# A change to a kernel

A Trainium2 kernel in Tile for eight cores. Each change is traced through the code before it is run; then its result is given, and at the end why.

## The inputs

From the reference program:

~~~python
D_MODEL = 1024
BATCH = 1
SEQ = 1024
DEPTH = 1
CHUNK = 64
D_MIX = D_MODEL
GDN_HEADS = 4
GDN_HEAD_DIM = 128
GDN_WIDTH = GDN_HEADS * GDN_HEAD_DIM
SC_WIDTH = D_MIX - GDN_WIDTH
SC_GROUPS = 8
GDN_CONV = 4
SC_CONV = 3
D_FF = -(-8 * D_MODEL // (3 * 256)) * 256
RMS_EPS = 1e-6
L2_EPS = 1e-6
Q_OFF = 0
K_OFF = GDN_WIDTH
V_OFF = 2 * GDN_WIDTH
Z_OFF = 3 * GDN_WIDTH
A_OFF = 4 * GDN_WIDTH
BETA_OFF = A_OFF + GDN_HEADS
SCB_OFF = BETA_OFF + GDN_HEADS
SCC_OFF = SCB_OFF + SC_WIDTH
SCH_OFF = SCC_OFF + SC_WIDTH
D_IN = SCH_OFF + SC_WIDTH
kernel_name = "hybrid_gdn_shortconv_adaln_block"
_drawn_inputs = setup_float32
def setup_float32(seed: int = 0) -> dict:
    key = jax.random.key(0)
    ks = jax.random.split(key, 20)
    f32 = jnp.float32
    nrm = lambda k, shape, scale: jax.random.normal(k, shape, f32) * scale
    dt = jnp.exp(jax.random.uniform(ks[8], (DEPTH, GDN_HEADS), f32, math.log(1e-3), math.log(1e-1)))
    return {
        "x": nrm(ks[0], (BATCH, SEQ, D_MODEL), 1.0),
        "c": nrm(ks[1], (BATCH, D_MODEL), 1.0),
        "w_ada": nrm(ks[2], (DEPTH, D_MODEL, 6 * D_MODEL), 0.5 * D_MODEL ** -0.5),
        "b_ada": nrm(ks[3], (DEPTH, 6 * D_MODEL), 0.02),
        "norm1_w": 1.0 + nrm(ks[4], (DEPTH, D_MODEL), 0.02),
        "w_in": nrm(ks[5], (DEPTH, D_MODEL, D_IN), D_MODEL ** -0.5),
        "conv_qkv_w": nrm(ks[6], (DEPTH, GDN_CONV, 3 * GDN_WIDTH), GDN_CONV ** -0.5),
        "A_log": jnp.log(jax.random.uniform(ks[7], (DEPTH, GDN_HEADS), f32, 1.0, 16.0)),
        "dt_bias": dt + jnp.log(-jnp.expm1(-dt)),
        "gdn_norm_w": 1.0 + nrm(ks[9], (DEPTH, GDN_HEAD_DIM), 0.02),
        "conv_short_w": nrm(ks[10], (DEPTH, SC_CONV, SC_WIDTH), SC_CONV ** -0.5),
        "w_out": nrm(ks[11], (DEPTH, D_MIX, D_MODEL), D_MIX ** -0.5),
        "norm2_w": 1.0 + nrm(ks[12], (DEPTH, D_MODEL), 0.02),
        "w_gate": nrm(ks[13], (DEPTH, D_MODEL, D_FF), D_MODEL ** -0.5),
        "w_up": nrm(ks[14], (DEPTH, D_MODEL, D_FF), D_MODEL ** -0.5),
        "w_down": nrm(ks[15], (DEPTH, D_FF, D_MODEL), D_FF ** -0.5),
        "norm_f_w": 1.0 + nrm(ks[16], (D_MODEL,), 0.02),
    }
def setup_float32(seed=0):
    import zlib
    import numpy as np
    out = dict(_drawn_inputs(seed))
    spreads = {}
    factors = {'norm1_w': 5.691, 'gdn_norm_w': 64.0, 'norm2_w': 53.549, 'norm_f_w': 8.744}
    for name, (base, spread) in spreads.items():
        noise = np.random.default_rng([zlib.crc32(name.encode()), seed]).standard_normal(out[name].shape)
        drawn = base * np.exp(spread * noise) if base else spread * noise
        out[name] = __import__('jax').numpy.asarray(drawn.astype(out[name].dtype))
    for name, factor in factors.items():
        out[name] = (out[name] * factor).astype(out[name].dtype)
    return out
def setup_inputs():
    return {k: jnp.asarray(v).astype(jnp.bfloat16) for k, v in setup_float32(0).items()}
~~~

## The kernel

This version passes the check below.

~~~python
import contextlib
import numpy as np
import ml_dtypes
import concourse.bass as bass
from concourse import mybir
from concourse.replica_groups import get_cc_xor_peer_info
ACT = mybir.ActivationFunctionType
ALU = mybir.AluOpType
AX = mybir.AxisListType
BF = mybir.dt.bfloat16
F32 = mybir.dt.float32
P = 128
LEVELS = (1, 2, 4, 8, 16, 32, 64)
def input_shard_spec():
    eight = ("core_a", "core_b", "hbm")
    return {"w_ada": (None, eight, None), "c": (None, eight),
            "w_gate": (None, None, "hbm"), "w_up": (None, None, "hbm"), "w_down": (None, "hbm", None)}
def _constants():
    i = np.arange(P)
    r, c = i[:, None], i[None, :]
    upper = (r <= c).astype(np.float32)
    mats = [
        (r == c).astype(np.float32),
        upper,
        -upper,
        np.where(c >= r, 0.0, -1e30),
        np.where(r > c, 0.0, -1e30),
    ]
    for s in LEVELS:
        same = (r // (2 * s)) == (c // (2 * s))
        mats.append((same & (r % (2 * s) >= s) & (c % (2 * s) < s)).astype(np.float32))
    return np.concatenate(mats, axis=1).astype(ml_dtypes.bfloat16)
def kernel(tc, ins, outs):
    E_ = mybir.EngineType
    with tc.manual_schedule(engines={E_.PE, E_.Activation, E_.DVE, E_.Pool, E_.SP}):
        _body(tc, ins, outs)
def _body(tc, ins, outs):
    nc = tc.nc
    V, S, G, T = nc.vector, nc.scalar, nc.gpsimd, nc.tensor
    groups = [list(range(8))]
    with tc.sbuf_pool(name="sb", bufs=1) as sb, tc.sbuf_pool(name="wst", bufs=1) as wst, \
            tc.psum_pool(name="ps", bufs=1) as pp:
        def ps(shape, dt=F32):
            return pp.tile(shape, dt, name="g", tag="g", bufs=4)
        def bank(tag, shape, dt=F32):
            return pp.tile(shape, dt, name=tag, tag=tag, bufs=1)
        bulk = []
        def dep(d, prev):
            tc.add_manual_dep(
                d.ins, prev.ins.name,
                mybir.DependencyInfo(mybir.DependencyClass.Sync, mybir.DependencyReason.DATA),
                reason="bounded DMA queue",
            )
        def load(out, in_, depth=3):
            d = nc.sync.dma_start(out=out, in_=in_)
            if len(bulk) >= depth:
                dep(d, bulk[-depth])
            bulk.append(d)
            return d
        const_np = _constants()
        ncm = const_np.shape[1]
        cdram = nc.inline_tensor(const_np, name="cmats")
        cm = sb.tile([P, ncm], BF, name="cm")
        wa = sb.tile([P, 2048], BF, name="wa", tag="oall")
        ccol = sb.tile([P, 1], BF, name="ccol")
        nc.sync.dma_start(out=ccol[:], in_=ins["c"][0, :].rearrange("(p o) -> p o", o=1))
        nc.sync.dma_start(out=wa[:], in_=ins["w_ada"][0, :, 0:2048])
        S.dma_start(out=cm[:, 0:P], in_=cdram[:, 0:P])
        row = lambda ap: ap.rearrange("(r f) -> r f", f=P)
        parc = sb.tile([48, P], BF, name="parc")
        G.dma_start(out=parc[:], in_=row(ins["conv_qkv_w"][0].rearrange("j n -> (j n)")))
        par = sb.tile([P, P], BF, name="par")
        V.memset(par[:], 0.0)
        S.dma_start(out=par[0:48, :], in_=row(ins["b_ada"][0]))
        G.dma_start(out=par[48:56, :], in_=row(ins["norm1_w"][0]))
        S.preload_act_table_set("natural_log_exp_and_others")
        pid = nc.sync.partition_id()
        xt = sb.tile([P, 1024], BF, name="xt")
        nc.sync.dma_start(out=xt[:], in_=ins["x"][0, bass.ds(pid * P, P), :])
        xh = sb.tile([4, 1024], BF, name="xh")
        nc.sync.dma_start(out=xh[:], in_=ins["x"][0, bass.ds(((pid + 7) & 7) * P + 124, 4), :])
        parb = sb.tile([P, P], BF, name="parb")
        V.memset(parb[:], 0.0)
        G.dma_start(out=parb[56:64, :], in_=row(ins["norm2_w"][0]))
        G.dma_start(out=parb[112:124, :], in_=row(ins["conv_short_w"][0].rearrange("j n -> (j n)")))
        G.dma_start(out=parb[124:125, :], in_=ins["gdn_norm_w"][0:1, :])
        dta = sb.tile([P, 8], BF, name="dta")
        G.dma_start(out=dta[:, 0:4], in_=ins["dt_bias"][0:1, :].to_broadcast([P, 4]))
        G.dma_start(out=dta[:, 4:8], in_=ins["A_log"][0:1, :].to_broadcast([P, 4]))
        mask_dram = nc.inline_tensor(
            np.array([[0.0]] + [[1.0]] * 7, dtype=np.float32), name="hmask")
        hm = sb.tile([P, 1], F32, name="hm")
        win = ins["w_in"][0].rearrange("(k p) n -> p k n", p=P)
        wab = sb.tile([P, 8, 8], BF, name="wab")
        def wtile():
            return wst.tile([P, 8, 512], BF, name="win", tag="win", bufs=9)
        def load_win(c0, depth=3):
            t = wtile()
            load(t[:, 0:4, :], win[:, 0:4, c0:c0 + 512], depth)
            load(t[:, 4:8, :], win[:, 4:8, c0:c0 + 512], depth)
            return t
        ones = sb.tile([P, P], BF, name="ones")
        V.memset(ones[:], 1.0)
        nones = sb.tile([P, P], BF, name="nones")
        V.memset(nones[:], -1.0)
        o128 = sb.tile([P, P], BF, name="o128")
        V.memset(o128[:], 1.0 / 128)
        o1024 = sb.tile([P, P], BF, name="o1024")
        V.memset(o1024[:], 1.0 / 1024)
        ceps = sb.tile([P, P], BF, name="ceps")
        V.memset(ceps[:], 2.0 ** -13)
        eps6 = sb.tile([P, 1], F32, name="eps6")
        V.memset(eps6[:], 1e-6)
        epsq = sb.tile([P, 1], F32, name="epsq")
        V.memset(epsq[:], 128e-12)
        mhalf = sb.tile([P, 4], F32, name="mhalf")
        V.memset(mhalf[:], -0.5)
        Q = sb.tile([P, 6, 2, 2, P], BF, name="Q", tag="big6")
        V.memset(Q[:], 0.0)
        Sl = sb.tile([P, 8, 64], BF, name="Sl")
        V.memset(Sl[:, 0, :], 0.0)
        def bc_h(m, n=4):
            return m.unsqueeze(1).to_broadcast([P, n, P])
        dump = bank("q1", [P, 4, P])
        def warm(n, dump=dump):
            for _ in range(n):
                T.matmul(dump[:], ones[:], bc_h(nones[:]), start=True, stop=True, skip_group_check=True)
        warm(7)
        ident = cm[:, 0:P]
        Um = cm[:, P:2 * P]
        nU = cm[:, 2 * P:3 * P]
        maskT = cm[:, 3 * P:4 * P]
        maskS = cm[:, 4 * P:5 * P]
        lvl = {s: cm[:, (5 + i) * P:(6 + i) * P] for i, s in enumerate(LEVELS)}
        ce = sb.tile([P, 1], F32, name="ce")
        S.activation(ce[:], ccol[:], ACT.Exp, scale=-1.0)
        V.tensor_scalar(ce[:], ce[:], 1.0, None, ALU.add)
        V.reciprocal(ce[:], ce[:])
        cact = sb.tile([P, 1], BF, name="cact")
        V.tensor_tensor(cact[:], ccol[:], ce[:], ALU.mult)
        al1 = sb.tile([P, 8, 16], F32, name="al1")
        al2 = sb.tile([P, 8, 32], F32, name="al2")
        rx = sb.tile([P, 8, 192], BF, name="rx")
        Sx = sb.tile([P, 8, 64], BF, name="Sx")
        stack = contextlib.ExitStack()
        cc = stack.enter_context(tc.collective(
            replica_groups=groups, shared_outs=[al1[:], al2[:], rx[:], Sx[:]], sems=4))
        def ada_send(pa, n, al, sem):
            st = sb.tile([P, n], F32, name=f"ms{n}")
            cp = V.tensor_copy(st[:], pa[:])
            inc = cc.remote_dma_broadcast_einops(al[:], st[:], remote_sem=cc.sems[sem], repeat="R p f -> S p R f")
            return cp, inc
        def a2a(dst, src, sem):
            inc = cc.remote_dma_broadcast_einops(dst, src, remote_sem=cc.sems[sem], rearrange="R P S F -> S P R F")
            cc.wait_inc(cc.sems[sem], inc, acquire=[dst])
        pc_ = ps([P, 48], BF)
        T.transpose(pc_[:], parc[:], cm[0:48, 0:48])
        tap = sb.tile([P, 48], F32, name="tap")
        V.tensor_scalar(tap[:], pc_[:], 0.5, None, ALU.mult)
        dgq = sb.tile([P, 3, 16, P], BF, name="dgq", tag="big12")
        dgs = sb.tile([P, 12, P], BF, name="dgs")
        def diag(gi, j, i, eng=V):
            c = j * 12 + gi * 4 + i
            if eng is S:
                S.activation(dgq[:, gi, j * 4 + i, :], ident, ACT.Copy, scale=tap[:, c:c + 1])
            else:
                eng.tensor_scalar(dgq[:, gi, j * 4 + i, :], ident, tap[:, c:c + 1], None, ALU.mult)
        for i in range(4):
            diag(1, 0, i)
        for i in range(2):
            diag(1, 1, i, S)
        diag(1, 3, 0, G)
        pa1 = ps([P, 16])
        for j in range(16):
            T.matmul(pa1[:, j:j + 1], wa[:, j * P:(j + 1) * P], cact[:], start=True, stop=True)
        cp1, inc1 = ada_send(pa1, 16, al1, 0)
        pp_ = ps([P, P], BF)
        T.transpose(pp_[:], par[:], ident)
        parT = sb.tile([P, P], F32, name="parT")
        S.activation(parT[:], pp_[:], ACT.Copy)
        w_k = wtile()
        for k in (0, 2, 4, 6):
            d = nc.sync.dma_start(out=w_k[:, k:k + 2, :], in_=win[:, k:k + 2, 512:1024])
            if k == 2:
                nc.sync.dma_start(out=hm[:], in_=mask_dram[bass.ds(pid, 1), :].to_broadcast([P, 1]))
                nc.sync.dma_start(out=wab[:], in_=win[:, :, 2048:2056])
            if k > 2:
                dep(d, cp1)
                bulk.append(d)
        load(cm[:, P:ncm], cdram[:, P:ncm])
        w_v = load_win(1024)
        w_q = load_win(0)
        w_z = load_win(1536)
        w_sc = load_win(2056 + 512)
        w_sh = load_win(2056 + 1024, 2)
        wa2 = wtile()[:].rearrange("p k n -> p (k n)")
        for hf in range(2):
            load(wa2[:, 2048 * hf:2048 * hf + 2048], ins["w_ada"][0, :, 2048 + 2048 * hf:4096 + 2048 * hf], 2)
        w_sb = load_win(2056, 2)
        nf = sb.tile([P, 1024], BF, name="nf")
        wo = [wtile(), wtile()]
        woutv = ins["w_out"][0].rearrange("(k p) n -> p k n", p=P)
        def load_wo(kh, after):
            for hf in range(2):
                d = load(wo[hf][:, 4 * kh:4 * kh + 4, :], woutv[:, 4 * kh:4 * kh + 4, hf * 512:(hf + 1) * 512], 2)
                if hf == 0:
                    dep(d, after)
        scr = sb.tile([P, 1024], BF, name="scr")
        ssx = sb.tile([P, 4], F32, name="ssx")
        scrh = sb.tile([4, 1024], BF, name="scrh")
        rsx = sb.tile([P, 2], F32, name="rsx")
        for i, (src, dst, n) in enumerate(((xt, scr, P), (xh, scrh, 4))):
            V.scalar_tensor_tensor(dst[:, 0:512], src[:, 0:512], 1.0, src[:, 0:512], ALU.mult, ALU.mult,
                                   accum_out=ssx[0:n, 2 * i:2 * i + 1])
            S.activation(dst[:, 512:1024], src[:, 512:1024], ACT.Square, accum_out=ssx[0:n, 2 * i + 1:2 * i + 2])
        for i in range(2, 4):
            diag(1, 1, i, S)
        for i in range(1, 4):
            diag(1, 3, i, G)
        xn = sb.tile([P, 1024], BF, name="xn", tag="n2")
        for i, n in ((0, P), (1, 4)):
            r = rsx[0:n, i:i + 1]
            V.tensor_scalar(r, ssx[0:n, 2 * i + 1:2 * i + 2], 1.0 / 1024, 1e-6, ALU.mult, ALU.add)
            S.activation(r, ssx[0:n, 2 * i:2 * i + 1], ACT.Ln, scale=1.0 / 1024, bias=r)
            S.activation(r, r, ACT.Exp, scale=-0.5)
        cc.wait_inc(cc.sems[0], inc1, acquire=[al1[:]])
        mod1 = sb.tile([P, 16], F32, name="mod1")
        V.tensor_reduce(out=mod1[:], in_=al1[:].rearrange("p r f -> p f r"), op=ALU.add, axis=AX.X)
        V.tensor_scalar(xn[:, 0:640], xt[:, 0:640], rsx[:, 0:1], None, ALU.mult)
        S.activation(xn[:, 640:1024], xt[:, 640:1024], ACT.Copy, scale=rsx[:, 0:1])
        V.tensor_tensor(mod1[:], mod1[:], parT[:, 0:16], ALU.add)
        G1 = sb.tile([P, 8], F32, name="G1")
        V.scalar_tensor_tensor(G1[:], mod1[:, 8:16], 1.0, parT[:, 48:56], ALU.add, ALU.mult)
        nea = sb.tile([P, 4], F32, name="nea")
        S.activation(nea[:], dta[:, 4:8], ACT.Exp)
        V.tensor_scalar(xh[:], xh[:], rsx[0:4, 1:2], hm[0:4, :], ALU.mult, ALU.mult)
        warm(1)
        shm = sb.tile([P, 8], F32, name="shm")
        V.tensor_scalar(shm[:], mod1[:, 0:8], hm[:], None, ALU.mult)
        warm(3)
        pt = [ps([P, 4, P], BF) for _ in range(2)]
        for k in range(8):
            T.transpose(pt[k // 4][:, k % 4, :], xn[:, k * P:(k + 1) * P], ident)
        pth = ps([P, 8, 4], BF)
        for k in range(8):
            T.transpose(pth[:, k, :], xh[:, k * P:(k + 1) * P], cm[0:4, 0:4])
        warm(3)
        for j in range(4):
            for i in range(4):
                diag(2, j, i, G)
        pb_ = bank("i1", [P, P], BF)
        T.transpose(pb_[:], parb[:], ident)
        parB = sb.tile([P, P], F32, name="parB")
        hT = sb.tile([P, 8, 132], BF, name="hT")
        hh_ = sb.tile([P, 8, 4], F32, name="hh_")
        def hmain(k):
            if k < 4 or k == 7:
                V.tensor_scalar(hT[:, k, 4:132], pt[k // 4][:, k % 4, :], G1[:, k:k + 1], mod1[:, k:k + 1], ALU.mult, ALU.add)
            else:
                S.activation(hT[:, k, 4:132], pt[1][:, k - 4, :], ACT.Identity, scale=G1[:, k:k + 1], bias=mod1[:, k:k + 1])
        for k in (0, 4, 1, 5, 2, 6):
            hmain(k)
        V.tensor_tensor(hh_[:], pth[:], G1[:].unsqueeze(2).to_broadcast([P, 8, 4]), ALU.mult)
        hmain(3)
        V.tensor_tensor(hT[:, :, 0:4], hh_[:], shm[:].unsqueeze(2).to_broadcast([P, 8, 4]), ALU.add)
        hmain(7)
        for i in range(4):
            diag(1, 2, i)
        xT = sb.tile([P, 8, P], BF, name="xT")
        S.activation(parB[:], pb_[:], ACT.Copy)
        KO = (0, 4, 1, 5, 2, 6, 3, 7)
        def run(gen):
            for _ in gen:
                pass
        def g_mm(dst, w, i, halo):
            for n, k in enumerate(KO):
                T.matmul(dst, w[:, k, i * P:(i + 1) * P], hT[:, k, 0 if halo else 4:132], start=n == 0, stop=n == 7)
                if n == 3:
                    yield
        def g_proj_halo(w, o, e0=S, e1=V):
            for pr in range(2):
                t = ps([P, 2, 132])
                for i in range(2):
                    yield from g_mm(t[:, i, :], w, 2 * pr + i, True)
                    if i == 0:
                        yield
                if (e0, e1)[pr] is S:
                    S.activation(o[:, 2 * pr:2 * pr + 2, :], t[:], ACT.Copy)
                else:
                    V.tensor_copy(o[:, 2 * pr:2 * pr + 2, :], t[:])
                yield
        def g_proj_plain(w, t):
            for i in range(4):
                yield from g_mm(t[:, i, :], w, i, False)
                yield
        def conv_mm(t, psb, gi, i, ti):
            for j in range(4):
                T.matmul(t[:, ti, :], dgq[:, gi, j * 4 + i, :], psb[:, i, 1 + j:129 + j], start=j == 0, stop=j == 3)
        tht = [sb.tile([P, 4, P], F32, name=f"tht{i}") for i in range(2)]
        nth = [0]
        def silu2(o, t, n, scale):
            th = tht[nth[0] % 2]
            nth[0] += 1
            S.activation(th[:, 0:n, :], t, ACT.Tanh, scale=scale)
            V.scalar_tensor_tensor(o, th[:, 0:n, :], 1.0, t, ALU.add, ALU.mult)
        def g_conv_silu(psb, gi, o):
            for g in range(2):
                t = ps([P, 2, P])
                for i in range(2):
                    conv_mm(t, psb, gi, 2 * g + i, i)
                    yield
                silu2(o[:, 2 * g:2 * g + 2, :], t[:], 2, 1.0)
        pab = bank("q0", [P, 8])
        for n, k in enumerate(KO):
            T.matmul(pab[:], hT[:, k, 4:132], wab[:, k, :], start=n == 0, stop=n == 7)
        ga = sb.tile([P, 4], F32, name="ga")
        V.tensor_tensor(ga[:], pab[:, 0:4], dta[:, 0:4], ALU.add)
        be = sb.tile([P, 4], F32, name="be")
        gm = sb.tile([P, 4], F32, name="gm")
        V.scalar_tensor_tensor(gm[:], ga[:], -1.0, ga[:], ALU.mult, ALU.max)
        S.activation(be[:], pab[:, 4:8], ACT.Exp, scale=-1.0)
        S.activation(gm[:], gm[:], ACT.Exp, scale=-1.0)
        S.activation(gm[:], gm[:], ACT.Ln, bias=1.0)
        S.preload_act_table_set("exp_and_others")
        V.scalar_tensor_tensor(gm[:], ga[:], 0.0, gm[:], ALU.max, ALU.add)
        gf = sb.tile([P, 4], F32, name="gf")
        V.scalar_tensor_tensor(gf[:], gm[:], -1.0, nea[:], ALU.mult, ALU.mult)
        ghl = sb.tile([P, 2, 4], BF, name="ghl")
        V.tensor_copy(ghl[:, 0, :], gf[:])
        V.tensor_tensor(ghl[:, 1, :], gf[:], ghl[:, 0, :], ALU.subtract)
        gU = sb.tile([P, 2, 4, P], BF, name="gU")
        pk = sb.tile([P, 4, 132], BF, name="pk")
        beta = sb.tile([P, 4], F32, name="beta")
        nbe = sb.tile([P, 4], F32, name="nbe")
        diag(0, 1, 0, S)
        gk = g_proj_halo(w_k, pk, V, S)
        V.tensor_scalar(be[:], be[:], 1.0, None, ALU.add)
        for _ in range(4):
            next(gk)
        V.reciprocal(beta[:], be[:])
        V.tensor_tensor(gU[:, 0], bc_h(Um), ghl[:, 0, :].unsqueeze(2).to_broadcast([P, 4, P]), ALU.mult)
        V.tensor_scalar(nbe[:], be[:], -1.0, None, ALU.mult)
        V.tensor_tensor(gU[:, 1], bc_h(Um), ghl[:, 1, :].unsqueeze(2).to_broadcast([P, 4, P]), ALU.mult)
        run(gk)
        gb = [ghl[:, i, :].unsqueeze(2).to_broadcast([P, 4, P]) for i in range(2)]
        E = sb.tile([P, 4, P], BF, name="E")
        ET = sb.tile([P, 4, P], BF, name="ET")
        egcb = sb.tile([P, 4, P], BF, name="egcb")
        egct = sb.tile([P, 4], F32, name="egct")
        eglc = sb.tile([P, 4], F32, name="eglc")
        kT = sb.tile([P, 4, P], BF, name="kT")
        ksq = sb.tile([P, 4, P], BF, name="ksq")
        tk = []
        vT = sb.tile([P, 4, P], BF, name="vT")
        pv = sb.tile([P, 4, 132], BF, name="pv")
        gv = g_proj_halo(w_v, pv)
        def step(gen, n):
            for _ in range(n):
                next(gen, None)
        for g in range(2):
            t = ps([P, 2, P])
            for i in range(2):
                conv_mm(t, pk, 1, 2 * g + i, i)
            hs = slice(2 * g, 2 * g + 2)
            silu2(kT[:, hs, :], t[:], 2, 1.0)
            V.tensor_tensor(ksq[:, hs, :], kT[:, hs, :], kT[:, hs, :], ALU.mult)
            if g == 0:
                step(gv, 2)
        pgc = bank("q1", [P, 4])
        T.matmul(pgc[:], Um, ghl[:, 0, :], start=True, stop=False)
        T.matmul(pgc[:], Um, ghl[:, 1, :], start=False, stop=True)
        gc = sb.tile([P, 2, 4], F32, name="gc")
        S.activation(gc[:, 0, :], pgc[:], ACT.Copy)
        S.activation(gc[:, 1, :], pgc[:], ACT.Copy, scale=-1.0)
        S.activation(egct[:], pgc[:], ACT.Exp)
        pD = bank("i0", [P, 4, P])
        T.matmul(pD[:], nones[:], gU[:, 0], start=True, stop=False)
        T.matmul(pD[:], nones[:], gU[:, 1], start=False, stop=False)
        T.matmul(pD[:], ident, bc_h(maskS), start=False, stop=True)
        for h in range(4):
            S.activation(E[:, h, :], pD[:, h, :], ACT.Exp, bias=gc[:, 0, h:h + 1])
        step(gv, 2)
        nar = sb.tile([P, 4], F32, name="nar")
        s1 = sb.tile([P, 4], F32, name="s1")
        rec = sb.tile([P, 4], F32, name="rec")
        X = sb.tile([P, 4, P], BF, name="X")
        Xm = sb.tile([P, 7, 4, P], BF, name="Xm", tag="act7")
        pG = []
        for g in range(2):
            t = ps([P, 2, P])
            for hh in range(2):
                h = 2 * g + hh
                T.matmul(t[:, hh, :], kT[:, h, :], kT[:, h, :], start=True, stop=True)
            pG.append(t)
        pss = bank("i1", [P, 4])
        for h in range(4):
            T.matmul(pss[:, h:h + 1], ksq[:, h, :], ones[:, 0:1], start=True, stop=True)
        TW = [sb.tile([P, 2, 2, P], BF, name=f"TW{g}") for g in range(2)]
        V.scalar_tensor_tensor(rec[:], pss[:], 1e-6, nbe[:], ALU.add, ALU.mult)
        V.tensor_scalar(s1[:], pss[:], 1e-6, None, ALU.add)
        V.reciprocal(nar[:], rec[:])
        for h in range(4):
            V.scalar_tensor_tensor(X[:, h, :], pG[h // 2][:, h % 2, :], nar[:, h:h + 1], E[:, h, :], ALU.mult, ALU.mult)
        for g in range(2):
            hs = slice(2 * g, 2 * g + 2)
            V.tensor_tensor(Xm[:, 0, hs], X[:, hs], bc_h(lvl[1], 2), ALU.mult)
            G.tensor_tensor(Xm[:, 1, hs], X[:, hs], bc_h(lvl[2], 2), ALU.mult)
        for g in range(2):
            V.tensor_tensor(TW[g][:, 0], Xm[:, 0, 2 * g:2 * g + 2], bc_h(ident, 2), ALU.add)
        ktok = sb.tile([P, 4, P], BF, name="ktok")
        nkw = sb.tile([P, 4, P], BF, name="nkw")
        kd = sb.tile([P, 4, P], BF, name="kd")
        narE = sb.tile([P, 4], F32, name="narE")
        br = sb.tile([P, 4], F32, name="br")
        eglI = sb.tile([P, 4, P], BF, name="eglI")
        def f_ktok():
            pDT = ps([P, 4, P])
            T.matmul(pDT[:], ones[:], gU[:, 0], start=True, stop=False, skip_group_check=True)
            T.matmul(pDT[:], ones[:], gU[:, 1], start=False, stop=False, skip_group_check=True)
            yield
            S.activation(egcb[:], pDT[:], ACT.Exp)
            S.activation(eglc[:], pDT[:, :, P - 1], ACT.Exp)
            yield
            T.matmul(pDT[:], ident, bc_h(maskT), start=False, stop=True, skip_group_check=True)
            for h in range(4):
                S.activation(ET[:, h, :], pDT[:, h, :], ACT.Exp, bias=gc[:, 1, h:h + 1])
                if h == 1:
                    yield
            yield
            ptk = ps([P, 4, P], BF)
            for h in range(4):
                T.transpose(ptk[:, h, :], kT[:, h, :], ident)
            S.activation(ktok[:], ptk[:], ACT.Copy)
            yield
            G.tensor_tensor(nkw[:], ktok[:], narE[:].unsqueeze(2).to_broadcast([P, 4, P]), ALU.mult)
            G.tensor_tensor(kd[:], ktok[:], ET[:, :, P - 1:P].to_broadcast([P, 4, P]), ALU.mult)
            G.tensor_tensor(eglI[:], bc_h(ident), eglc[:].unsqueeze(2).to_broadcast([P, 4, P]), ALU.mult)
            yield
        gkt = f_ktok()
        step(gv, 4)
        step(gkt, 1)
        for g in range(2):
            q0 = bank(f"i{g}", [P, 2, P])
            for hh in range(2):
                T.matmul(q0[:, hh, :], ident, ident, start=True, stop=False)
                T.matmul(q0[:, hh, :], Xm[:, 0, 2 * g + hh, :], ident, start=False, stop=True)
            S.activation(TW[g][:, 1], q0[:], ACT.Copy)
        fillers = []
        def F(n):
            while n > 0 and fillers:
                gen, left = fillers[0]
                try:
                    next(gen)
                    n -= 1
                    left -= 1
                    if left == 0:
                        fillers.pop(0)
                    else:
                        fillers[0] = (gen, left)
                except StopIteration:
                    fillers.pop(0)
        qT = sb.tile([P, 4, P], BF, name="qT")
        pq = sb.tile([P, 4, 132], BF, name="pq")
        vv = sb.tile([P, 4, P], BF, name="vv")
        qsq = sb.tile([P, 4, P], BF, name="qsq")
        qd = sb.tile([P, 4, P], BF, name="qd")
        attn = sb.tile([P, 4, P], BF, name="attn")
        zs = sb.tile([P, 4, P], BF, name="zs")
        yT = sb.tile([P, 8, P], BF, name="yT")
        pc = sb.tile([P, 4, 132], BF, name="pc")
        uc = sb.tile([P, 4, 132], BF, name="uc")
        sbb = sb.tile([P, 4, P], BF, name="sbb")
        box = {}
        def f_vv():
            ptv = ps([P, 4, P], BF)
            for h in range(4):
                T.transpose(ptv[:, h, :], vT[:, h, :], ident)
            yield
            for g in range(2):
                hs = slice(2 * g, 2 * g + 2)
                V.tensor_tensor(vv[:, hs], ptv[:, hs], br[:, hs].unsqueeze(2).to_broadcast([P, 2, P]), ALU.mult)
                yield
        def f_attn():
            S.activation(qsq[:], qT[:], ACT.Square, scale=1.024)
            G.tensor_tensor(qd[:], qT[:], egcb[:], ALU.mult)
            pKQ = ps([P, 4, P])
            for h in range(4):
                T.matmul(pKQ[:, h, :], kT[:, h, :], qT[:, h, :], start=True, stop=True)
            V.tensor_tensor(attn[:, 0:2], pKQ[:, 0:2], ET[:, 0:2], ALU.mult)
            yield
            V.tensor_tensor(attn[:, 2:4], pKQ[:, 2:4], ET[:, 2:4], ALU.mult)
            yield
        def f_ada2():
            pa2 = ps([P, 32])
            for j in range(32):
                T.matmul(pa2[:, j:j + 1], wa2[:, j * P:(j + 1) * P], cact[:], start=True, stop=True)
                if j % 8 == 7:
                    yield
            _, box["inc2"] = ada_send(pa2, 32, al2, 1)
            yield
        def f_z():
            for g in range(2):
                t = ps([P, 2, P])
                for i in range(2):
                    yield from g_mm(t[:, i, :], w_z, 2 * g + i, False)
                    yield
                silu2(zs[:, 2 * g:2 * g + 2, :], t[:], 2, 0.5)
            G.tensor_scalar(zs[:], zs[:], parB[:, 124:125], 0.5, ALU.mult, ALU.mult)
        def f_sh():
            for pr in range(2):
                t = ps([P, 2, 132])
                for i in range(2):
                    yield from g_mm(t[:, i, :], w_sh, 2 * pr + i, True)
                    if i == 0:
                        yield
                V.tensor_tensor(uc[:, 2 * pr:2 * pr + 2, :], t[:], pc[:, 2 * pr:2 * pr + 2, :], ALU.mult)
                yield
        def f_sb():
            t = ps([P, 4, P])
            yield from g_proj_plain(w_sb, t)
            S.activation(sbb[:], t[:], ACT.Copy)
            yield
        def f_scconv():
            t = ps([P, 4, P])
            for i in range(4):
                for j in range(3):
                    T.matmul(t[:, i, :], dgs[:, j * 4 + i, :], uc[:, i, 2 + j:130 + j], start=j == 0, stop=j == 2)
                yield
            V.tensor_tensor(yT[:, 4:8, :], t[:], sbb[:], ALU.mult)
            yield
        PA = sb.tile([P, 4, P], BF, name="PA")
        oA = sb.tile([P, 4, P], BF, name="oA")
        pO = []
        def f_pa():
            tpa = ps([P, 4, P])
            for h in range(4):
                T.matmul(tpa[:, h, :], TW[h // 2][:, 0, h % 2, :], attn[:, h, :], start=True, stop=True)
            S.activation(PA[:], tpa[:], ACT.Copy)
            yield
            yield
            pOA = ps([P, 4, P])
            for h in range(4):
                T.matmul(pOA[:, h, :], nkw[:, h, :], PA[:, h, :], start=True, stop=True)
            V.tensor_tensor(oA[:], pOA[:], qd[:], ALU.add)
            pO.extend(bank(f"q{g}", [P, 2, P]) for g in range(2))
            for g in range(2):
                for hh in range(2):
                    T.matmul(pO[g][:, hh, :], vv[:, 2 * g + hh, :], PA[:, 2 * g + hh, :], start=hh == 0, stop=False, skip_group_check=True)
            yield
        def f_xt():
            px = ps([P, 8, P], BF)
            for k in range(8):
                T.transpose(px[:, k, :], xt[:, k * P:(k + 1) * P], ident)
                if k == 3:
                    yield
            V.tensor_copy(xT[:], px[:])
            yield
        A = 1000
        gvc, gq, gz = g_conv_silu(pv, 2, vT), g_proj_halo(w_q, pq), f_z()
        gqc = g_conv_silu(pq, 0, qT)
        fillers += [(gv, A), (gvc, A), (gq, 5), (f_vv(), A), (gq, A), (gz, 4), (gqc, A), (f_ada2(), A), (gz, A),
                    (f_attn(), A)]
        for i in range(2, 7):
            G.tensor_tensor(Xm[:, i], X[:], bc_h(lvl[LEVELS[i]]), ALU.mult)
            if i == 3:
                G.tensor_tensor(br[:], s1[:], mhalf[:], ALU.pow)
                G.tensor_tensor(br[:], br[:], beta[:], ALU.mult)
                G.tensor_tensor(narE[:], nar[:], egct[:], ALU.mult)
        qb = [bank(f"q{g}", [P, 256]) for g in range(2)]
        ib = [bank(f"i{g}", [P, 128]) for g in range(2)]
        def lcopy(g, out, src):
            if g:
                V.tensor_copy(out, src)
            else:
                S.activation(out, src, ACT.Copy)
        rest = [(0, i) for i in range(4)] + [(1, 1), (1, 2), (1, 3)] + [(j, i) for j in (2, 3) for i in range(4)]
        for li in range(1, 7):
            s = LEVELS[li]
            nb = 64 // s
            half = lambda ap, b: ap.rearrange("p (b t i) -> p b t i", t=2, i=s)[:, :, b, :]
            for g in range(2):
                qp = qb[g][:, 0:128].rearrange("p (h b i) -> p h b i", h=2, i=s)
                for hh in range(2):
                    T.matmul(qp[:, hh], Xm[:, li, 2 * g + hh, :], half(TW[g][:, 1, hh, :], 1), start=True, stop=True)
                qall = Q[:, li - 1, g].rearrange("p h c -> p (h c)")
                lcopy(g, half(qall, 1), qb[g][:, 0:128].rearrange("p (b i) -> p b i", i=s))
            F(1)
            wadd = []
            for g in range(2):
                tw = TW[g]
                qs = Q[:, li - 1, g]
                tpw = ib[g][:].rearrange("p (h b i) -> p h b i", h=2, i=s)
                tpt = qb[g][:, 128:256].rearrange("p (h b i) -> p h b i", h=2, i=s)
                if li < 6:
                    for hh in range(2):
                        T.matmul(tpw[:, hh], tw[:, 0, hh, :], half(qs[:, hh, :], 1), start=True, stop=True)
                for hh in range(2):
                    T.matmul(tpt[:, hh], ident, half(tw[:, 0, hh, :], 0), start=True, stop=False)
                    T.matmul(tpt[:, hh], qs[:, hh, :], half(tw[:, 0, hh, :], 0), start=False, stop=True)
                dst = half(tw[:, 1].rearrange("p h c -> p (h c)"), 1)
                lcopy(g, half(tw[:, 0].rearrange("p h c -> p (h c)"), 0), qb[g][:, 128:256].rearrange("p (b i) -> p b i", i=s))
                wadd.append((dst, g))
            if li < 6:
                for dst, g in wadd:
                    V.tensor_tensor(dst, dst, ib[g][:].rearrange("p (b i) -> p b i", i=s), ALU.add)
            for eng in (V, S, V if li % 2 else S):
                if rest:
                    diag(0, *rest.pop(0), eng)
            step(gkt, 1)
            if li < 6:
                F(2)
        def diag_sc(j, eng=G):
            eng.tensor_scalar(dgs[:, j, :], ident, parB[:, 112 + j:113 + j], None, ALU.mult)
        for j in range(6):
            diag_sc(j)
        Pk = sb.tile([P, 4, P], BF, name="Pk")
        ABs = sb.tile([P, 4, 2, 192], BF, name="ABs")
        pab_ = [[ps([P, 2, 192]) for e in range(2)], [bank(f"i{e}", [P, 2, 192]) for e in range(2)]]
        for g in range(2):
            for e in range(2):
                for hh in range(2):
                    T.matmul(pab_[g][e][:, hh, 0:P], ident, eglI[:, 2 * g + hh, :], start=hh == 0, stop=False, skip_group_check=True)
        for g in range(2):
            t = bank(f"q{g}", [P, 2, P])
            for hh in range(2):
                T.matmul(t[:, hh, :], TW[g][:, 0, hh, :], kd[:, 2 * g + hh, :], start=True, stop=True)
            if g == 0:
                V.tensor_copy(Pk[:, 0:2, :], t[:])
            else:
                S.activation(Pk[:, 2:4, :], t[:], ACT.Copy)
        F(2)
        for g in range(2):
            for e in range(2):
                for hh in range(2):
                    h = 2 * g + hh
                    T.matmul(pab_[g][e][:, hh, 0:P], nkw[:, h, :], Pk[:, h, :], start=False, stop=False, skip_group_check=True)
                    T.matmul(pab_[g][e][:, hh, P:192], Pk[:, h, :], vv[:, h, 64 * e:64 * e + 64], start=False, stop=hh == 1, skip_group_check=True)
            V.tensor_copy(ABs[:, 2 * g:2 * g + 2, 0, :], pab_[g][0][:])
            abc = S.activation(ABs[:, 2 * g:2 * g + 2, 1, :], pab_[g][1][:], ACT.Copy)
        a2a(rx[:], ABs[:].rearrange("p h e f -> p (h e) f"), 2)
        load_wo(1, abc)
        for j in range(6, 12):
            diag_sc(j, G if j < 9 else V)
        gsh = f_sh()
        F(10)
        fillers += [(g_proj_halo(w_sc, pc, S, S), A), (gsh, 4), (f_pa(), A), (gsh, A), (f_sb(), A), (f_scconv(), A), (f_xt(), A)]
        pS = bank("i0", [P, 64])
        V.tensor_copy(Sl[:, 1, :], rx[:, 0, P:192])
        for j in range(1, 7):
            T.matmul(pS[:], rx[:, j, 0:P], Sl[:, j, :], start=True, stop=True)
            last = V.tensor_tensor(Sl[:, j + 1, :], pS[:], rx[:, j, P:192], ALU.add)
            F(2)
        a2a(Sx[:], Sl[:], 3)
        load_wo(0, last)
        load(nf[:], ins["norm_f_w"].rearrange("(o n) -> o n", o=1).to_broadcast([P, 1024]))
        S.preload_act_table_set("natural_log_exp_and_others")
        pWt = [bank("i1", [P, 4, P]), ps([P, 2, P]), ps([P, 2, P])]
        pW = [pWt[0][:, m, :] for m in range(4)] + [pWt[1 + m // 2][:, m % 2, :] for m in range(4)]
        wfirst, wlast = (0, 4, 6), (3, 5, 7)
        def f_wo():
            for m in range(8):
                for k in range(4, 8):
                    T.matmul(pW[m], wo[m // 4][:, k, (m % 4) * P:(m % 4 + 1) * P], yT[:, k, :],
                             start=(m in wfirst and k == 4), stop=False, skip_group_check=True)
                yield
        fillers.append((f_wo(), A))
        identf = sb.tile([P, P], F32, name="identf")
        V.tensor_copy(identf[:], ident)
        while not pO:
            F(1)
        F(3)
        Sxh = Sx[:].rearrange("p (h e) c -> p h (e c)", e=2)
        cc.wait_inc(cc.sems[1], box["inc2"], acquire=[al2[:]])
        stack.close()
        hx = sb.tile([P, 8, P], BF, name="hx")
        prr = sb.tile([P, 1024], BF, name="prr")
        oall = sb.tile([P, 8, 1024], BF, name="oall", tag="oall")
        G.memset(oall[:, 1:8, :], 0.0)
        cc = stack.enter_context(tc.collective(
            replica_groups=groups, shared_outs=[hx[:], prr[:], oall[:]], sems=6))
        def pair_send(dst, src, sem):
            n = 16
            for arm in tc.SwitchCoreId([mybir.EngineType.Pool], n=128):
                to = get_cc_xor_peer_info(arm.logical, 1)
                assert bin(to.peer_dma_mask).count("1") == n
                cc.remote_dma(dst, src, remote_sem=cc.sems[sem], pid=to.peer_pid,
                              routing_id=to.peer_routing_id, dma_engine_mask=to.peer_dma_mask)
            cc.wait_inc(cc.sems[sem], n, acquire=[dst])
        mod2 = sb.tile([P, 32], F32, name="mod2")
        V.tensor_reduce(out=mod2[:], in_=al2[:].rearrange("p r f -> p f r"), op=ALU.add, axis=AX.X)
        V.tensor_tensor(mod2[:], mod2[:], parT[:, 16:48], ALU.add)
        G2 = sb.tile([P, 8], F32, name="G2")
        V.scalar_tensor_tensor(G2[:], mod2[:, 16:24], 1.0, parB[:, 56:64], ALU.add, ALU.mult)
        rso = sb.tile([P, 4, P], F32, name="rso")
        sqo = sb.tile([P, 4, P], BF, name="sqo")
        zr = sb.tile([P, 4, P], BF, name="zr")
        yz = sb.tile([P, 4, P], BF, name="yz")
        pn2t = bank("i0", [P, 4, P])
        for g in range(2):
            hs = slice(2 * g, 2 * g + 2)
            T.matmul(pn2t[:, hs, :], ceps[:], qsq[:, hs, :], start=g == 0, stop=False, skip_group_check=True)
        for g in range(2):
            hs = slice(2 * g, 2 * g + 2)
            for hh in range(2):
                T.matmul(pO[g][:, hh, :], Sxh[:, 2 * g + hh, :], oA[:, 2 * g + hh, :], start=False, stop=hh == 1, skip_group_check=True)
            S.activation(sqo[:, hs, :], pO[g][:], ACT.Square)
            V.tensor_tensor(yz[:, hs, :], pO[g][:], zs[:, hs, :], ALU.mult)
        for g in range(2):
            hs = slice(2 * g, 2 * g + 2)
            F(1)
            T.matmul(pn2t[:, hs, :], o128[:], sqo[:, hs, :], start=False, stop=g == 1, skip_group_check=True)
            S.activation(rso[:, hs, :], pn2t[:, hs, :], ACT.Ln, bias=epsq[:])
            S.activation(zr[:, hs, :], rso[:, hs, :], ACT.Exp, scale=-0.5)
            V.tensor_tensor(yT[:, hs, :], yz[:, hs, :], zr[:, hs, :], ALU.mult)
        F(1000)
        x1T = sb.tile([P, 8, P], F32, name="x1T", tag="big6")
        sq2 = sb.tile([P, 8, P], BF, name="sq2")
        pn2 = bank("i0", [P, P])
        for m0, m1 in ((0, 4), (4, 6), (6, 8)):
            for k in range(4):
                for m in range(m0, m1):
                    T.matmul(pW[m], wo[m // 4][:, k, (m % 4) * P:(m % 4 + 1) * P], yT[:, k, :],
                             start=False, stop=(m in wlast and k == 3), skip_group_check=True)
        for m in range(8):
            V.scalar_tensor_tensor(x1T[:, m, :], pW[m], mod2[:, m:m + 1], xT[:, m, :], ALU.mult, ALU.add)
            S.activation(sq2[:, m, :], x1T[:, m, :], ACT.Square)
            T.matmul(pn2[:], o1024[:], sq2[:, m, :], start=m == 0, stop=m == 7)
        xg = sb.tile([P, 8, P], BF, name="xg", tag="n2")
        rs2 = sb.tile([P, P], F32, name="rs2")
        rs2b = sb.tile([P, P], BF, name="rs2b")
        S.activation(rs2[:], pn2[:], ACT.Ln, bias=eps6[:])
        S.activation(rs2b[:], rs2[:], ACT.Exp, scale=-0.5)
        h2T = sb.tile([P, 8, P], BF, name="h2T")
        for m in range(8):
            if m < 4:
                G.tensor_scalar(xg[:, m, :], x1T[:, m, :], G2[:, m:m + 1], None, ALU.mult)
            else:
                V.tensor_scalar(xg[:, m, :], x1T[:, m, :], G2[:, m:m + 1], None, ALU.mult)
        for q in range(4):
            V.tensor_tensor(xg[:, 2 * q:2 * q + 2, :], xg[:, 2 * q:2 * q + 2, :], bc_h(rs2b[:], 2), ALU.mult)
            for m in (2 * q, 2 * q + 1):
                if m % 2:
                    S.activation(h2T[:, m, :], xg[:, m, :], ACT.Identity, bias=mod2[:, 8 + m:9 + m])
                else:
                    V.tensor_scalar(h2T[:, m, :], xg[:, m, :], mod2[:, 8 + m:9 + m], None, ALU.add)
        pair_send(hx[:], h2T[:], 4)
        g2b = sb.tile([P, 1024], BF, name="g2b")
        tg = [bank("q0", [P, 512]), bank("q1", [P, 512])]
        for m in range(8):
            T.transpose(tg[m // 4][:, (m % 4) * P:(m % 4 + 1) * P], mod2[:, 24 + m:25 + m].to_broadcast([P, P]), identf[:])
        for q in range(2):
            S.activation(g2b[:, 512 * q:512 * q + 512], tg[q][:], ACT.Copy)
        S.preload_act_table_set("silu_and_others")
        wgv = ins["w_gate"][0].rearrange("(k p) n -> p k n", p=P)
        wuv = ins["w_up"][0].rearrange("(k p) n -> p k n", p=P)
        wdv = ins["w_down"][0].rearrange("(f p) n -> p f n", p=P)
        fgs = [(0, 4), (4, 4), (8, 3)]
        wgu, wds = [], []
        for f0, n in fgs:
            c = slice(f0 * P, (f0 + n) * P)
            gu = []
            for wv in (wgv, wuv):
                wt = wtile()
                load(wt[:, 0:4, 0:n * P], wv[:, 0:4, c])
                load(wt[:, 4:8, 0:n * P], wv[:, 4:8, c])
                gu.append(wt)
            wgu.append(gu)
        for f0, n in fgs:
            wd = wtile()
            wdt = wd[:].rearrange("p k n -> p (k n)").rearrange("p (f n) -> p f n", n=1024)
            for hf in range(2):
                load(wdt[:, 2 * hf:min(n, 2 * hf + 2), :], wdv[:, f0 + 2 * hf:f0 + min(n, 2 * hf + 2), :])
            wds.append(wdt)
        act = sb.tile([P, 2, 11, P], BF, name="act", tag="act7")
        sg = [sb.tile([P, 4, P], BF, name=f"sg{i}") for i in range(2)]
        xnf = sb.tile([P, 1024], F32, name="xnf", tag="big12")
        prs = sb.tile([P, 1024], BF, name="prs")
        blocks = ((0, 512), (512, 896), (896, 1024))
        def down(who, dst, c0, c1, first=True):
            for f in range(11):
                T.matmul(dst, act[:, who, f, :], wds[f // 4][:, f % 4, c0:c1],
                         start=first and f == 0, stop=first and f == 10, skip_group_check=True)
        for who in range(2):
            h = (h2T, hx)[who]
            for gi, (f0, n) in enumerate(fgs):
                pg = ps([P, 4, P])
                for k in range(8):
                    for i in range(n):
                        T.matmul(pg[:, i, :], wgu[gi][0][:, k, i * P:(i + 1) * P], h[:, k, :],
                                 start=k == 0 and i == 0, stop=k == 7 and i == n - 1, skip_group_check=True)
                pu = ps([P, 4, P])
                for i in range(n):
                    for k in range(8):
                        T.matmul(pu[:, i, :], wgu[gi][1][:, k, i * P:(i + 1) * P], h[:, k, :], start=k == 0, stop=k == 7)
                s_ = sg[gi % 2]
                S.activation(s_[:, 0:n, :], pg[:, 0:n, :], ACT.Silu)
                V.tensor_tensor(act[:, who, f0:f0 + n, :], pu[:, 0:n, :], s_[:, 0:n, :], ALU.mult)
            if who == 1:
                continue
            for f in range(11):
                V.tensor_tensor(wds[f // 4][:, f % 4, :], wds[f // 4][:, f % 4, :], g2b[:], ALU.mult)
        for nn, tag in enumerate(("i0", "q0")):
            sl = slice(512 * nn, 512 * nn + 512)
            t = bank(tag, [P, 512])
            down(1, t[:], 512 * nn, 512 * nn + 512)
            if nn == 0:
                V.tensor_copy(prs[:, sl], t[:])
            else:
                S.activation(prs[:, sl], t[:], ACT.Copy)
        pair_send(prr[:], prs[:], 5)
        S.preload_act_table_set("natural_log_exp_and_others")
        pdn = [bank("i1", [P, 512]), bank("q1", [P, 384]), ps([P, 128])]
        for d, (c0, c1) in zip(pdn, blocks):
            for m in range(c0 // P, c1 // P):
                T.matmul(d[:, m * P - c0:m * P - c0 + P], x1T[:, m, :], identf[:], start=m * P == c0, stop=False, skip_group_check=True)
        ssf = sb.tile([P, 4], F32, name="ssf")
        rsf = sb.tile([P, 1], F32, name="rsf")
        for i, (d, (c0, c1)) in enumerate(zip(pdn, blocks)):
            down(0, d[:], c0, c1, False)
            T.matmul(d[:], ident, prr[:, c0:c1], start=False, stop=True, skip_group_check=True)
            S.activation(scr[:, c0:c1], d[:], ACT.Square, accum_out=ssf[:, i:i + 1])
            V.tensor_tensor(xnf[:, c0:c1], d[:], nf[:, c0:c1], ALU.mult)
            if i == 1:
                V.tensor_tensor(ssf[:, 3:4], ssf[:, 0:1], ssf[:, 1:2], ALU.add)
                V.tensor_scalar(ssf[:, 3:4], ssf[:, 3:4], 1.0 / 1024, 1e-6, ALU.mult, ALU.add)
        S.activation(rsf[:], ssf[:, 2:3], ACT.Ln, scale=1.0 / 1024, bias=ssf[:, 3:4])
        S.activation(rsf[:], rsf[:], ACT.Exp, scale=-0.5)
        of = sb.tile([P, 1024], BF, name="of")
        V.tensor_scalar(of[:, 0:512], xnf[:, 0:512], rsf[:], None, ALU.mult)
        S.activation(of[:, 512:832], xnf[:, 512:832], ACT.Copy, scale=rsf[:])
        V.tensor_scalar(of[:, 832:1024], xnf[:, 832:1024], rsf[:], None, ALU.mult)
        dies = ((1, 4), (4, 8))
        for arm in tc.SwitchCoreId([mybir.EngineType.Pool], n=128):
            rank = arm.logical % 8
            for hf in range(2):
                sl = slice(512 * hf, 512 * hf + 512)
                if rank:
                    to = get_cc_xor_peer_info(arm.logical, rank)
                    cc.remote_dma(oall[:, rank, sl], of[:, sl], remote_sem=cc.sems[2 * (rank >= 4) + hf],
                                  pid=to.peer_pid, routing_id=to.peer_routing_id, dma_engine_mask=to.peer_dma_mask)
                    continue
                if hf == 0:
                    cc.wait_entry_barrier(synchronizes=[])
                for d, (r0, r1) in enumerate(dies):
                    n = sum(bin(get_cc_xor_peer_info(arm.logical + r, r).peer_dma_mask).count("1") for r in range(r0, r1))
                    cc.wait_inc(cc.sems[2 * d + hf], n, acquire=[oall[:, r0:r1, sl]])
        stack.close()
        ov = outs[0].rearrange("b (r p) f -> p (b r) f", p=P)
        nc.sync.dma_start(out=ov[:, 0, :], in_=of[:])
        for hf in range(2):
            sl = slice(512 * hf, 512 * hf + 512)
            for r0, r1 in dies:
                nc.sync.dma_start(out=ov[:, r0:r1, sl], in_=oall[:, r0:r1, sl])
~~~

## The check

Each version is built for the chip and then run in the instruction-level simulator with its race detector on. The run must end, and the outputs must be finite and agree with the reference within bounds. A version can fail by a data race, a semaphore race, a deadlock, NaN or inf, wrong values, a read of memory that it has not written, or a refusal by the build. The simulator fills memory that was never written with NaN and refuses most reads of bytes that still belong to an earlier tile. Tile gives a tile its slot at its first write; tiles of one tag take their slots in the order in which the code first writes them, while other ready work may be reordered; a deadlock over slots is found when the kernel is built.

## Change 1, to the kernel above

~~~diff
--- before.py
+++ after.py
@@ -248,6 +248,8 @@
         for j in range(4):
             for i in range(4):
                 diag(2, j, i, G)
+        for i in range(2):
+            diag(0, 0, i, G)
         pb_ = bank("i1", [P, P], BF)
         T.transpose(pb_[:], parb[:], ident)
         parB = sb.tile([P, P], F32, name="parB")
@@ -424,9 +426,7 @@
             T.matmul(pDT[:], ident, bc_h(maskT), start=False, stop=True, skip_group_check=True)
             for h in range(4):
                 S.activation(ET[:, h, :], pDT[:, h, :], ACT.Exp, bias=gc[:, 1, h:h + 1])
-                if h == 1:
-                    yield
-            yield
+                yield
             ptk = ps([P, 4, P], BF)
             for h in range(4):
                 T.transpose(ptk[:, h, :], kT[:, h, :], ident)
@@ -434,7 +434,7 @@
             yield
             G.tensor_tensor(nkw[:], ktok[:], narE[:].unsqueeze(2).to_broadcast([P, 4, P]), ALU.mult)
             G.tensor_tensor(kd[:], ktok[:], ET[:, :, P - 1:P].to_broadcast([P, 4, P]), ALU.mult)
-            G.tensor_tensor(eglI[:], bc_h(ident), eglc[:].unsqueeze(2).to_broadcast([P, 4, P]), ALU.mult)
+            V.tensor_tensor(eglI[:], bc_h(ident), eglc[:].unsqueeze(2).to_broadcast([P, 4, P]), ALU.mult)
             yield
         gkt = f_ktok()
         step(gv, 4)
@@ -558,8 +558,7 @@
         A = 1000
         gvc, gq, gz = g_conv_silu(pv, 2, vT), g_proj_halo(w_q, pq), f_z()
         gqc = g_conv_silu(pq, 0, qT)
-        fillers += [(gv, A), (gvc, A), (gq, 5), (f_vv(), A), (gq, A), (gz, 4), (gqc, A), (f_ada2(), A), (gz, A),
-                    (f_attn(), A)]
+        fillers += [(gv, A), (gvc, A), (gq, 5), (f_vv(), A), (gq, A), (g_proj_halo(w_sc, pc, S, S), A)]
         for i in range(2, 7):
             G.tensor_tensor(Xm[:, i], X[:], bc_h(lvl[LEVELS[i]]), ALU.mult)
             if i == 3:
@@ -569,11 +568,7 @@
         qb = [bank(f"q{g}", [P, 256]) for g in range(2)]
         ib = [bank(f"i{g}", [P, 128]) for g in range(2)]
         def lcopy(g, out, src):
-            if g:
-                V.tensor_copy(out, src)
-            else:
-                S.activation(out, src, ACT.Copy)
-        rest = [(0, i) for i in range(4)] + [(1, 1), (1, 2), (1, 3)] + [(j, i) for j in (2, 3) for i in range(4)]
+            S.activation(out, src, ACT.Copy)
         for li in range(1, 7):
             s = LEVELS[li]
             nb = 64 // s
@@ -584,6 +579,7 @@
                     T.matmul(qp[:, hh], Xm[:, li, 2 * g + hh, :], half(TW[g][:, 1, hh, :], 1), start=True, stop=True)
                 qall = Q[:, li - 1, g].rearrange("p h c -> p (h c)")
                 lcopy(g, half(qall, 1), qb[g][:, 0:128].rearrange("p (b i) -> p b i", i=s))
+            step(gkt, 1)
             F(1)
             wadd = []
             for g in range(2):
@@ -603,10 +599,8 @@
             if li < 6:
                 for dst, g in wadd:
                     V.tensor_tensor(dst, dst, ib[g][:].rearrange("p (b i) -> p b i", i=s), ALU.add)
-            for eng in (V, S, V if li % 2 else S):
-                if rest:
-                    diag(0, *rest.pop(0), eng)
-            step(gkt, 1)
+            if li > 2:
+                step(gkt, 1)
             if li < 6:
                 F(2)
         def diag_sc(j, eng=G):
@@ -639,11 +633,16 @@
             abc = S.activation(ABs[:, 2 * g:2 * g + 2, 1, :], pab_[g][1][:], ACT.Copy)
         a2a(rx[:], ABs[:].rearrange("p h e f -> p (h e) f"), 2)
         load_wo(1, abc)
+        todo = [(0, 2), (0, 3), (1, 1), (1, 2), (1, 3)] + [(j, i) for j in (2, 3) for i in range(4)]
+        for n, (j, i) in enumerate(todo):
+            diag(0, j, i, S if n % 3 == 1 else V)
         for j in range(6, 12):
-            diag_sc(j, G if j < 9 else V)
-        gsh = f_sh()
+            diag_sc(j)
+        while fillers and fillers[0][0] is gq:
+            F(1)
+        fillers[:0] = [(gqc, A), (f_attn(), A)]
         F(10)
-        fillers += [(g_proj_halo(w_sc, pc, S, S), A), (gsh, 4), (f_pa(), A), (gsh, A), (f_sb(), A), (f_scconv(), A), (f_xt(), A)]
+        fillers += [(f_ada2(), A), (f_sb(), A), (f_pa(), A), (gz, A), (f_sh(), A), (f_scconv(), A), (f_xt(), A)]
         pS = bank("i0", [P, 64])
         V.tensor_copy(Sl[:, 1, :], rx[:, 0, P:192])
         for j in range(1, 7):
~~~

### Trace

1. The hunks, in order.
 - `diag(0, 0, i, G)` for i = 0, 1 is added: Pool writes `dgq[:, 0, 0:2]`.
 - `f_ktok` yields after each of the four ET exponentials.
 - `eglI` moves from Pool to Vector.
 - The first `fillers` list loses `gz`, `gqc`, `f_ada2` and `f_attn`, and gains the `w_sc` projection.
 - `lcopy` always uses Scalar, and `rest` is gone.
 - A `step(gkt, 1)` comes after the Q part of each level, with a second one when li > 2.
 - After the `rx` exchange, 13 `diag` calls appear from `todo`, all `diag_sc(6..11)` go to Pool, a `while` on `gq` is added, `gqc` and `f_attn` go to the front, and the tail list becomes `f_ada2, f_sb, f_pa, gz, f_sh, f_scconv, f_xt`.

2. Is every gi = 0 tap diagonal written before `gqc` reads it? (0,0) and (0,1) come from the new Pool calls, and (1,0) from the kept `diag(0, 1, 0, S)`. `todo` holds (0,2), (0,3), (1,1), (1,2), (1,3) and eight for j = 2, 3: 13. The total is 16, and `todo` precedes the insertion of `gqc`. Covered. The operands of the new Pool calls, `ident` and `tap`, are in SBUF, which Pool may read.

3. Does `f_ktok` finish in time? Its yields are: 1 first matmuls, 2 `egcb`/`eglc`, 3 to 6 the ET heads, 7 `ktok`, 8 `nkw`, `kd`, `eglI`. One step is taken before the loop. li=1 reaches 2, li=2 reaches 3, li=3 reaches 5, li=4 reaches 7, li=5 reaches 8. All three products exist before the post-loop `eglI` and `kd` matmuls. `narE` is set at `if i == 3`, ahead of the loop. `eglI` on Vector has two SBUF inputs, both starting at partition 0, so the quadrant hazard the Trainium skill describes for Vector inputs does not arise.

4. Fillers inside the levels. `gv` has already taken 2+2+4 = 8 steps, so it only stops.
 - li=1: `gvc` yields 1, 2, 3.
 - li=2: `gvc` 4, then `gvc` ends with `vT` done, and `gq` 1, 2.
 - li=3: `gq` 3, 4, 5; the limit of 5 pops it.
 - li=4: `f_vv` 1, 2, 3.
 - li=5: `gq` 6, 7, 8.
 - li=6: `gq` ends and the `w_sc` projection yields 1.
 The later `F(2)` brings that projection to 3, so the new `while` finds a different head and does nothing. `gq` is complete, so `pq` is ready for `gqc`.

5. Can the four slots of PSUM tag `g` deadlock? At li=4, `gq`'s second tile, `ptv` and `ptk` are live together, and `pDT` ended with ET head 3 in the step before: three at most. After the levels, the half-done `w_sc` tile plus the two of `pab_[0]` make three. In `F(10)`, `pab_[0]` has been copied out, so `w_sc`'s tile and one of `gqc` or `f_attn` are live. No cycle appears.

6. `F(10)` goes: `gqc` 4 yields, then it ends; `f_attn` 2; the `w_sc` projection 4 to 7. The state loop gives 6 × `F(2)` = 12: `w_sc` 8, `f_ada2` 5, `f_sb` 6 of its 9. `box["inc2"]` is set by `f_ada2`'s last segment, so the later `cc.wait_inc(cc.sems[1], box["inc2"], ...)` has its value. Each core sends `rx` before waiting for it, and the ada send still precedes its own wait, on its own semaphore: no circular wait follows.

7. Where is `gz` by the time `zs` is read? `while not pO: F(1)` runs `f_sb` 7 to 9 and `f_pa` 1 to 3. The third segment of `f_pa` fills `pO`, and the loop leaves. `F(3)` then ends `f_pa`, which costs no count, and advances `gz` by three yields. This holds as long as the earlier counts leave `pO` unfilled, since `gz` stands directly after `f_pa` and `pO` is the exit condition.

8. What has `f_z` written after three yields? Each `g` has two `i`, each with one yield inside `g_mm` (n == 3) and one after it: four yields per `g`. The first `silu2(zs[:, 0:2, :], ...)` runs only on the fifth `next`; the second half and `G.tensor_scalar(zs[:], zs[:], parB[:, 124:125], ...)` run on the ninth. After three, nothing of `zs` is written.

9. Does another line advance `gz` before the read? After `F(3)` come `stack.close()`, `mod2`, `G2`, the `ceps` matmuls, then the loop with `V.tensor_tensor(yz[:, hs, :], pO[g][:], zs[:, hs, :], ALU.mult)`. None of them calls `F`. The next `F(1)` is in the following loop, and `F(1000)` later still. In the old version `gz` sat in the first list and was drained in front of `f_pa`; in the new version its old entries `(gz, 4)` and `(gz, A)` are both removed, and its only place is behind `f_pa`. No other line writes `zs`.

10. Would the dependency tracker reorder this? It takes accesses in the order traced, so the Vector reads of `zs` precede its first write, and the later `silu2` becomes a write after a read. Both halves of `zs` are therefore read with no data, on every schedule.

11. The rest of the tail: `f_sh` reads a completed `pc`, `f_scconv` follows `f_sh` and `f_sb`, and `f_wo` comes last, with two `g` slots held until `x1T`. The reuse of the `win` slots for the feed-forward weights is traced after `F(1000)`. Nothing fails earlier there.

12. Weighing: the `diag`, `f_ktok`, slot and semaphore checks hold. The certain fault is the read of `zs` in the `yz` product before `f_z` has produced it. The forecast is a read of never-written memory; NaN in the output would be only its consequence, and a refusal by the build over the unwritten tile is the nearest alternative.

Verdict before the run: it reads memory that it has not written, or goes out of bounds (chance of passing: 3 in 100).

### Result

The version read memory that it had not written, or went out of bounds.

~~~text
concourse.bass_interp.WorkerFailure: Worker process crashed during simulation: 3 (exit code 1), 4 (exit code 1), 6 (exit code 1)
Worker 3 raised RuntimeError: Attempt to read data for sbuf tensor zs_556 (id: 102) accessed memory that's uninitialized
(The other workers' errors are in this exception's `raised`, and on stderr.)
~~~

## Trying a fix

Steps 7 to 9 found this fault. The message names `zs_556`, the tile `zs`, whose first read is the `yz` product in the code after `F(3)`. Worker 3's error is the one printed. The repair must drain `gz` before `f_pa` fills `pO`, so its queue position changes.

~~~diff
--- before.py
+++ after.py
@@ -643,5 +643,5 @@
         fillers[:0] = [(gqc, A), (f_attn(), A)]
         F(10)
-        fillers += [(f_ada2(), A), (f_sb(), A), (f_pa(), A), (gz, A), (f_sh(), A), (f_scconv(), A), (f_xt(), A)]
+        fillers += [(gz, A), (f_ada2(), A), (f_sb(), A), (f_pa(), A), (f_sh(), A), (f_scconv(), A), (f_xt(), A)]
         pS = bank("i0", [P, 64])
         V.tensor_copy(Sl[:, 1, :], rx[:, 0, P:192])
~~~

The state loop's 12 counts become `w_sc` 1, `gz` 8 and `f_ada2` 3, so `zs` is whole and both `Tanh` calls precede the table preload. `f_ada2` ends before `f_pa`, so `box["inc2"]` is set in time. Its send now follows the `Sx` send but adds no wait for a peer of its own. Each added generator holds one `g` slot at a time. A second hidden fault is the remaining risk. Chance of passing: 88 in 100.

The patched version passed the check.

The run confirms that draining `gz` ahead of `f_pa` cures the fault; the patched version was not run on a chip. It moves `gz` from behind `f_pa` into the state loop, and the ada send moves behind the `Sx` send. The sentence that the repair "must drain `gz` before `f_pa` fills `pO`" is too strong: by the code, `F(9)` for `F(3)` would also finish `zs` before the read.

## Why change 1 failed

The check's text decides the case: memory never written holds NaN, and a read of it can fail the version, as the read of `zs` in the `yz` product does here. Before the change, `gz` stood in the first `fillers` list, ahead of `f_pa`, so `zs` was complete when `pO` was full. A chip would be harmed too: by the code, `yz` would be built from leftover SBUF bytes and go into `yT` and the output (not run).

The trace in hindsight. Steps 7 to 9, which decided the case, hold. The counts of steps 2, 3 and 6 hold too: 13 + 2 + 1 = 16 diagonals; `f_ktok` reaches 8 at li=5; in the failing version the state loop's 12 counts are 1 for the `w_sc` projection, 5 for `f_ada2` and 6 of the 9 of `f_sb`.

The result settles the choice that step 12 left open: the simulator stopped at the read, with no build refusal. The patched version keeps the changes of steps 2 and 3, so they pass in simulation; on a chip they were not run.

To carry over. When a change reorders filler generators that are drained by count or until a flag is set, count the yields each has taken at every read of what it writes. A generator placed behind the one that sets the exit flag gets only the counts issued after it.
